# A change to a kernel

A Trainium2 kernel in Tile. Each change is traced through the code before it is run; then its result is given, and at the end why.

## The inputs

From the reference program:

~~~python
D_MODEL = 1024
BATCH = 1
SEQ = 2048
DEPTH = 1
CHUNK = 64
D_MLSTM = D_MODEL // 2
D_POOL = D_MODEL - D_MLSTM
N_HEADS = 4
HEAD_DIM = D_MLSTM // N_HEADS
CONV_WIDTH = 4
POOL_WINDOWS = (2, 4, 8, 16)
N_POOL_GROUPS = len(POOL_WINDOWS)
POOL_GROUP_DIM = D_POOL // N_POOL_GROUPS
N_EXPERT_GROUPS = 4
EXPERTS_PER_GROUP = 8
N_EXPERTS = N_EXPERT_GROUPS * EXPERTS_PER_GROUP
TOP_K = 2
D_EXPERT = D_MODEL // 2
MOE_BLOCK = 128
EPS = 1e-6
COL_U = 0
COL_V = COL_U + D_MLSTM
COL_O = COL_V + D_MLSTM
COL_I = COL_O + D_MLSTM
COL_F = COL_I + N_HEADS
COL_P = COL_F + N_HEADS
IN_COLS = COL_P + D_POOL
kernel_name = "hybrid_mlstm_pool_hmoe_block"
_drawn_inputs = setup_inputs
def setup_inputs(seed: int = 0) -> dict:
    key = jax.random.key(seed)
    ks = jax.random.split(key, 28)
    L = DEPTH
    def nrm(k, shape, scale):
        return jax.random.normal(k, shape, jnp.float32) * scale
    return {
        'x': nrm(ks[0], (BATCH, SEQ, D_MODEL), 1.0),
        'c': nrm(ks[1], (BATCH, D_MODEL), 1.0),
        'ada_w': nrm(ks[2], (L, D_MODEL, 6 * D_MODEL), D_MODEL ** -0.5),
        'ada_b': nrm(ks[3], (L, 6 * D_MODEL), 0.02),
        'norm1_g': 1.0 + nrm(ks[4], (L, D_MODEL), 0.02),
        'w_in': nrm(ks[5], (L, D_MODEL, IN_COLS), D_MODEL ** -0.5),
        'conv_w': nrm(ks[6], (L, CONV_WIDTH, D_MLSTM), CONV_WIDTH ** -0.5),
        'conv_b': nrm(ks[7], (L, D_MLSTM), 0.02),
        'w_q': nrm(ks[8], (L, N_HEADS, HEAD_DIM, HEAD_DIM), HEAD_DIM ** -0.5),
        'w_k': nrm(ks[9], (L, N_HEADS, HEAD_DIM, HEAD_DIM), HEAD_DIM ** -0.5),
        'b_igate': nrm(ks[10], (L, N_HEADS), 0.1),
        'b_fgate': jnp.linspace(3.0, 6.0, N_HEADS, dtype=jnp.float32)[None, :] + nrm(ks[11], (L, N_HEADS), 0.1),
        'mlstm_norm_g': 1.0 + nrm(ks[12], (L, D_MLSTM), 0.02),
        'mlstm_skip': 1.0 + nrm(ks[13], (L, D_MLSTM), 0.1),
        'w_pool': nrm(ks[14], (L, N_POOL_GROUPS, POOL_GROUP_DIM, POOL_GROUP_DIM), POOL_GROUP_DIM ** -0.5),
        'b_pool': nrm(ks[15], (L, D_POOL), 0.02),
        'pool_scale': 1.0 + nrm(ks[16], (L, D_POOL), 0.1),
        'w_out': nrm(ks[17], (L, D_MODEL, D_MODEL), D_MODEL ** -0.5),
        'norm2_g': 1.0 + nrm(ks[18], (L, D_MODEL), 0.02),
        'w_router_group': nrm(ks[19], (L, D_MODEL, N_EXPERT_GROUPS), D_MODEL ** -0.5),
        'b_router_group': nrm(ks[20], (L, N_EXPERT_GROUPS), 0.01),
        'w_router_expert': nrm(ks[21], (L, D_MODEL, N_EXPERTS), D_MODEL ** -0.5),
        'b_router_expert': nrm(ks[22], (L, N_EXPERTS), 0.01),
        'w_expert_gate': nrm(ks[23], (L, N_EXPERTS, D_MODEL, D_EXPERT), D_MODEL ** -0.5),
        'w_expert_up': nrm(ks[24], (L, N_EXPERTS, D_MODEL, D_EXPERT), D_MODEL ** -0.5),
        'w_expert_down': nrm(ks[25], (L, N_EXPERTS, D_EXPERT, D_MODEL), D_EXPERT ** -0.5),
        'final_g': 1.0 + nrm(ks[26], (D_MODEL,), 0.02),
    }
def setup_inputs(seed=0):
    import zlib
    import numpy as np
    out = dict(_drawn_inputs(seed))
    spreads = {}
    factors = {'b_igate': 200.0,
     'mlstm_norm_g': 3.791,
     'b_pool': 3.513,
     'b_router_group': 14.089,
     'b_router_expert': 15.047,
     'final_g': 21.64,
     'norm2_g': 2.682}
    for name, (base, spread) in spreads.items():
        noise = np.random.default_rng([zlib.crc32(name.encode()), seed]).standard_normal(out[name].shape)
        drawn = base * np.exp(spread * noise) if base else spread * noise
        out[name] = jnp.asarray(drawn.astype(out[name].dtype))
    for name, factor in factors.items():
        out[name] = (out[name] * factor).astype(out[name].dtype)
    return out
~~~

## The kernel

This version passes the check below. Parts that the changes do not touch are left out, as marked.

~~~python
from contextlib import ExitStack
import concourse.bass as bass
import concourse.tile as tile
from concourse import mybir
from concourse.bass import ds
from concourse._compat import with_exitstack
F32 = mybir.dt.float32
F32R = mybir.dt.float32r
BF16 = mybir.dt.bfloat16
I32 = mybir.dt.int32
AF = mybir.ActivationFunctionType
OP = mybir.AluOpType
AX = mybir.AxisListType
PSUM = bass.MemoryType.PSUM
DRAM = bass.MemoryType.DRAM
P = 128
T = 2048
D = 1024
# ... lines 19 to 21 left out
EPS = 1e-6
NE = 32
# ... lines 24 to 26 left out
KT = D // P
CH = 512
NT = CH // P
NC = T // CH
CAP = T
# ... lines 32 to 35 left out
NB = 3
SF = 2
SR = P // 2
# ... lines 39 to 41 left out
def row_ap(ap, n, parts=P):
    return bass.AP(tensor=ap.tensor, offset=ap.offset, ap=[[0, parts], [1, n]])
@with_exitstack
def body(ctx, tc, x, c, ada_w, ada_b, norm1_g, w_in, conv_w, conv_b, w_q, w_k, b_igate, b_fgate,
# ... lines 46 to 48 left out
    V, S, G, PE, SP = nc.vector, nc.scalar, nc.gpsimd, nc.tensor, nc.sync
    x2 = x.rearrange("b s d -> (b s) d")
    o2 = out.rearrange("b s d -> (b s) d")
    dram = ctx.enter_context(tc.tile_pool(name="dram", bufs=1, space=DRAM))
    acc = dram.tile([T, D], F32, name="acc")
    h2d = dram.tile([T, D], F32, name="h2d")
    table = dram.tile([NE * CAP, 2], F32, name="table")
    const = ctx.enter_context(tc.tile_pool(name="const", bufs=1))
    ident = const.tile([P, P], F32, name="ident")
    V.memset(ident, 1.0)
    G.affine_select(ident, ident, pattern=[[-1, P]], compare_op=OP.is_equal, fill=0.0, base=0, channel_multiplier=1)
    gfd = dram.tile([1, D], F32, name="gfd")
    mad = dram.tile([NC, NH, 2, NT, P], F32, name="mad")
    base_e = const.tile([P, NE], F32, name="base_e")
    G.iota(base_e, pattern=[[CAP, NE]], base=0, channel_multiplier=0, allow_small_or_imprecise_dtypes=True)
    carry = const.tile([P, NE], F32, name="carry")
    V.memset(carry, 0.0)
    slots = const.tile([P, NB, 2, NE], F32, name="slots")
    gts = [slots[:, b, 1, :] for b in range(NB)]
    gix = [const.tile([P, NE], I32, name=f"gix{b}") for b in range(NB)]
    six = [const.tile([P, NE], I32, name=f"six{b}") for b in range(NB)]
    lim = const.tile([P, NE], F32, name="lim")
    pay_l = const.tile([P, 2, 2, 2], F32, name="pay_l")
    si_l = const.tile([P, 2, 2], I32, name="si_l")
    place = const.tile([NE, NB, NE], F32, name="place")
# ... lines 74 to 80 stand in the diff
            G.iota(place[:, b, at], pattern=[[step, n]], base=first_rank, channel_multiplier=0,
                   allow_small_or_imprecise_dtypes=True)
    def full_at(q):
        return rank_at[q] < N_FULL
    def half_at(q):
        return N_FULL <= rank_at[q] < N_FULL + N_HALF
    def open_at(q):
        return q != NE - 1 and (rank_at[q] < OPEN_HALF or N_FULL + N_HALF <= rank_at[q] < OPEN_NONE or q < SF)
    ecol = const.tile([P, 1], F32, name="ecol")
    G.iota(ecol, pattern=[[0, 1]], base=0, channel_multiplier=1, allow_small_or_imprecise_dtypes=True)
    def indices(b, cols, pin=lambda i: i):
        tok = slots[:, b, 0, cols]
        pin(V.tensor_scalar(gix[b][:, cols], tok, float(T - 1), None, op0=OP.min))
        pin(V.tensor_copy(six[b][:, cols], tok))
    hx = ctx.enter_context(tc.tile_pool(name="hx", bufs=1))
# ... lines 96 to 99 left out
    def rsqrt(pool, v, shape, name, pin=lambda i: i):
        y = pool.tile(shape, F32, name=name)
        t = pool.tile(shape, F32, name=name + "_t")
        pin(V.tensor_scalar(y.bitcast(I32), v.bitcast(I32), -0.5, 1597463007.0, op0=OP.mult, op1=OP.add))
        for _ in range(3):
            pin(V.scalar_tensor_tensor(t, v, -0.5, y, op0=OP.mult, op1=OP.mult))
            pin(V.tensor_tensor(t, t, y, op=OP.mult))
            pin(V.scalar_tensor_tensor(y, t, 1.5, y, op0=OP.add, op1=OP.mult))
        return y
# ... lines 109 to 112 left out
    with ExitStack() as actx:
        ca = actx.enter_context(tc.tile_pool(name="ca", bufs=1))
        wk = actx.enter_context(tc.tile_pool(name="wk", bufs=2))
        small = actx.enter_context(tc.tile_pool(name="small", bufs=2))
# ... lines 117 to 134 left out
        S.dma_start(ab, bass.AP(tensor=ada_b.tensor, offset=ada_b.offset, ap=[[KT, P], [D, 2], [1, KT]]))
# ... lines 136 to 145 left out
        def ada_sum(six, a, slow=False):
            for j in range(KT):
                w = wk.tile([P, D], F32, name="adaw", tag="x1", bufs=NT)
                first(SP.dma_start(w, aw[:, j, six * D:(six + 1) * D]))
                sc = silc[:, j:j + 1]
                if slow:
                    S.activation(a if j == 0 else w, w, AF.Copy, scale=sc)
                    if j:
                        G.tensor_tensor(a, a, w, op=OP.add)
                elif j == 0:
# ... lines 156 to 159 left out
        def ada_col(six, dst, bias, g):
            a = wk.tile([P, D], F32, name="adaacc", tag="bcs", bufs=2)
            yield from ada_sum(six, a)
# ... lines 163 to 169 left out
        def ada_row(six, dst, g, slow=False):
            yield from ada_sum(six, dst, slow)
            for _ in range(6 if slow else 0):
                yield
            for hf in range(2):
                s = slice(hf * 512, hf * 512 + 512)
                b = wk.tile([P, 512], F32, name="adab", tag="xrh", bufs=3)
                SP.dma_start(b, row_ap(ada_b[0, six * D + hf * 512:six * D + hf * 512 + 512], 512))
# ... lines 178 to 213 left out
        hhs = [hx.tile([P, KT // 2, CH], F32R, name="hh", tag="h", bufs=4) for _ in range(2)]
        hls = [hx.tile([P, KT // 2, CH], F32R, name="hl", tag="h", bufs=4) for _ in range(2)]
# ... lines 216 to 236 left out
        def fetch(spec):
            kind, g, kh = spec
            ks = slice(kh * HK, (kh + 1) * HK)
            if kind == "w":
                raw = hx.tile([P, 2, 512], F32, name="wraw", tag=f"wraw{pos[0] % 2}")
                SP.dma_start(raw, w_out[0, kh * 2 * P:(kh + 1) * 2 * P, g * 512:g * 512 + 512]
                             .rearrange("(i p) n -> p i n", p=P))
            else:
                w = 264 if (kind, g) == ("v", 0) else 256
                raw = hx.tile([P, HK, w], F32, name="wraw", tag=f"wraw{pos[0] % 2}")
                c0 = cols_of[kind] + g * 256
                first(SP.dma_start(raw[:, :, 0:256], wi[:, ks, c0:c0 + 256]))
                if w == 264:
                    G.tensor_copy(raw[:, :, 256:264], wif[:, ks, :])
            raw_q.append(raw)
        def prepare():
            raw = raw_q.pop(0)
            hi = hx.tile(list(raw.shape), F32R, name="whi", tag="whi", bufs=2)
            lo = hx.tile(list(raw.shape), F32R, name="wlo", tag="wlo", bufs=2)
            for i in split(hi, lo, raw):
                first(i)
            unit_q.append((hi, lo))
# ... lines 259 to 319 left out
        def out_w(ch, hf, tiles, ss, need_y):
            cs = slice(hf * 512, hf * 512 + 512)
            t0, nt = tiles[0], len(tiles)
            tk = slice(t0 * P, (t0 + nt) * P)
            pb = [big([P, 512]) for _ in tiles]
            for n, kk in enumerate((2, 3, 0, 1)):
# ... lines 326 to 329 left out
                for i in range(2):
# ... lines 331 to 335 left out
                    ys.append((yh, yl))
# ... lines 337 to 346 left out
            for t in tiles:
                r = (ch * NT + t) * P
                xr = wk.tile([P, 512], F32, name="xrh", bufs=3)
                SP.dma_start(xr, x2[r:r + P, cs])
                if hf == 0:
                    x1s[ch, t] = wk.tile([P, D], F32, name="x1", bufs=NT)
                x1 = x1s[ch, t]
                V.tensor_tensor(x1[:, cs], pb[t - t0], gate_a[:, cs], op=OP.mult)
                (V if nt < NT or (hf and t % 2) else G).tensor_tensor(x1[:, cs], x1[:, cs], xr, op=OP.add)
                if hf:
                    SP.dma_start(acc[r:r + P, :], x1)
                junk = wk.tile([P, 512], BF16, name="junk2", tag="junk2", bufs=1)
                S.activation(junk, x1[:, cs], AF.Square, accum_out=ss[:, t:t + 1, hf:hf + 1])
            urgent.close()
        def make_hT(ch):
            ss = small.tile([P, NT], F32, name="ss1")
            xs = [xqs[ch, t] for t in range(NT)]
            for t in range(NT):
                junk = wk.tile([P, D], BF16, name="junk", tag="t2k", bufs=2)
                S.activation(junk, xs[t], AF.Square, accum_out=ss[:, t:t + 1])
            V.tensor_scalar(ss, ss, 1.0 / D, EPS, op0=OP.mult, op1=OP.add)
            rs = rsqrt(small, ss, [P, NT], "rs1")
# ... lines 369 to 575 left out
        def second(ch, ss2, tiles):
            t0, nt = tiles[0], len(tiles)
            last = ch == NC - 1 and tiles[-1] == NT - 1
            ss = small.tile([P, nt], F32, name="ss2s")
            V.tensor_tensor(ss, ss2[:, t0:t0 + nt, 0], ss2[:, t0:t0 + nt, 1], op=OP.add)
            V.tensor_scalar(ss, ss, 1.0 / D, EPS, op0=OP.mult, op1=OP.add)
            rs = rsqrt(small, ss, [P, nt], "rs2")
# ... lines 583 to 826 left out
        first(V.tensor_tensor(bps, bp, pscl, op=OP.mult))
# ... lines 828 to 839 left out
        G.affine_select(pen, pen, pattern=[[1, P]], compare_op=OP.is_ge, fill=1.0e30, base=0, channel_multiplier=-1)
        upper = ca.tile([P, P], BF16, name="upper")
        V.memset(upper, 1.0)
        G.affine_select(upper, upper, pattern=[[1, P]], compare_op=OP.is_gt, fill=0.0, base=0, channel_multiplier=-1)
# ... lines 844 to 848 left out
        G.iota(i32m, pattern=[[1, NE]], base=0, channel_multiplier=0, allow_small_or_imprecise_dtypes=True)
        i128 = ca.tile([P, P], F32, name="i128")
        G.iota(i128, pattern=[[1, P]], base=0, channel_multiplier=0, allow_small_or_imprecise_dtypes=True)
        iott = ca.tile([P, T // P], F32, name="iott")
        G.iota(iott, pattern=[[P, T // P]], base=0, channel_multiplier=1, allow_small_or_imprecise_dtypes=True)
# ... lines 854 to 859 left out
        first(V.memset(fill[:, :, 0:1], 2.0 * T))
# ... lines 861 to 865 left out
        for ch in range(NC):
            if ch:
                load_x(ch + 1)
            if ch == 0:
                ada = ada_rest()
                side.append(ada)
            else:
                side.append(second(ch - 1, ss2, range(NT)))
                if ch == NC - 1:
                    side.append(table_slots())
# ... lines 876 to 909 left out
            def need_y():
                finish(ml)
                if not done:
                    for _ in y_mul():
                        pass
                    done.append(1)
            done = []
            for tiles in groups(ch):
# ... lines 918 to 921 left out
                if ch == NC - 1:
                    side.append(second(ch, ss2, tiles))
# ... lines 924 to 926 left out
    def late_blocks(lp):
# ... lines 928 to 934 left out
        keep = tc.keep_in_program_order
        shut = [q for q in range(NE) if not open_at(q)]
        runs = []
        for q in shut:
            for r in runs:
                if half_at(q) == half_at(r[0]) and full_at(q) == full_at(r[0]) and (len(r) == 1 or q - r[-1] == r[1] - r[0]):
                    r.append(q)
                    break
            else:
                runs.append([q])
        runs = [(r, slice(r[0], r[-1] + 1, r[1] - r[0] if len(r) > 1 else 1)) for r in runs]
# ... lines 946 to 949 left out
        for b in range(1, CAP // P):
            for r, at in runs if b < NB else [(None, slice(0, NE))]:
                if r and b == 1 and full_at(r[0]):
                    continue
                least = P + SR if r and b == 1 and half_at(r[0]) else b * P
                keep(V.scalar_tensor_tensor(nb[:, at], cnts[0:1, at], float(least), nb[:, at], op0=OP.is_gt, op1=OP.add))
                yield
        keep(V.tensor_tensor_scan(inc, one, nb, 0.0, op0=OP.mult, op1=OP.add))
# ... lines 958 to 962 left out
        keep(V.tensor_reduce(ej, le, axis=AX.X, op=OP.add))
# ... lines 964 to 968 left out
        for r, at in runs:
            keep(V.memset(one[:, at], 2.0 if full_at(r[0]) else 1.0))
            yield
        keep(V.tensor_tensor(nb, nb, one, op=OP.add))
# ... lines 973 to 979 left out
        keep(V.tensor_reduce(jj, le, axis=AX.X, op=OP.add))
        yield
        keep(V.tensor_tensor(bj, bj, jj, op=OP.subtract))
# ... lines 983 to 991 left out
    with ExitStack() as mctx:
        cm = mctx.enter_context(tc.tile_pool(name="cm", reuse_waits="tile", bufs=1))
        wb = mctx.enter_context(tc.tile_pool(name="wb", reuse_waits="tile", bufs=2))
        ps = mctx.enter_context(tc.tile_pool(name="psm", reuse_waits="tile", bufs=2, space=PSUM))
        late = late_blocks(cm)
# ... lines 997 to 999 left out
        raws, units, xgs, loads = {}, {}, {}, []
        cnt_p = cm.tile([1, NE], I32, name="cnt_p")
        def load(e):
            if e >= NE:
                return
            if e < SF:
# ... lines 1006 to 1010 left out
            for m, src in enumerate((eg, eu)):
                for h in range(2):
                    raw = hx.tile([P, 4, 512], F32, name="eraw", tag="h", bufs=4)
                    loads.append(SP.dma_start(raw, src[:, h * 4:h * 4 + 4, :]))
                    raws[e, m, 2 * h], raws[e, m, 2 * h + 1] = raw[:, 0:2, :], raw[:, 2:4, :]
            for q in range(4):
                raw = hx.tile([P, 1, D], F32, name="eraw", tag="whi" if q < 2 else "wlo", bufs=2)
                loads.append(SP.dma_start(raw, ed[:, q:q + 1, :]))
                raws[e, 2, q] = raw
        keep = tc.keep_in_program_order
        on_pool = ((1, 1), (2, 1), (2, 3))
        def split_w(e, m, qs=range(4)):
# ... lines 1023 to 1025 left out
            for q in qs:
                bufs = 2 if m == 0 and q < 2 else 1
                hi = wb.tile([P, n, w], F32R, name="ehi", tag=f"ehi{m}{q}", bufs=bufs)
                lo = wb.tile([P, n, w], F32R, name="elo", tag=f"elo{m}{q}", bufs=bufs)
                i, j = split(hi, lo, raws[e, m, q], G if (m, q) in on_pool else V)
# ... lines 1031 to 1033 left out
        def gather(e, b, n=P):
            if e >= NE:
                return
            xg = xgs[e, 1] if b == 2 else hx.tile([P, D], F32, name="xg", tag=f"wraw{b}")
            keep(G.indirect_dma_start(out=xg[0:n], out_offset=None, in_=h2d[:, :], bounds_check=T - 1, oob_is_err=False,
                                      in_offset=bass.IndirectOffsetOnAxis(ap=gix[b][0:n, e:e + 1], axis=0)))
            xgs[e, b] = xg
        def gather_further(e):
            if e < NE and full_at(e):
                gather(e, 1)
            elif e < NE and half_at(e):
                gather(e, 1, SR)
        def x_t(e, b):
            xg = xgs[e, b]
            n = "" if b == 0 else "i"
            xh = wb.tile([P, KT, P], F32R, name="xh" + n, bufs=1)
            xl = wb.tile([P, KT, P], F32R, name="xl" + n, bufs=1)
            for q in range(2):
                p_ = ps.tile([P, 4, P], F32, name="pxt", tag="pxt", bufs=2)
                for j in range(4):
                    PE.transpose(p_[:, j, :], xg[:, q * 4 + j::KT], ident)
                s = slice(q * 4, q * 4 + 4)
                keep(S.activation(xh[:, s, :], p_, AF.Copy))
                keep(V.tensor_tensor(xl[:, s, :], p_, xh[:, s, :].bitcast(F32), op=OP.subtract))
            return xh, xl
# ... lines 1059 to 1062 left out
        class Block:
            def __init__(self, e, b, x):
                self.e, self.b, (self.xh, self.xl) = e, b, x
                self.pg = ps.tile([P, DE], F32, name="pg", bufs=1)
                self.a = wb.tile([P, DE], F32, name="act", bufs=1)
                self.ah = wb.tile([P, 4, P], F32R, name="ah", bufs=1)
                self.al = wb.tile([P, 4, P], F32R, name="al", bufs=1)
                self.pus, self.py, self.y = {}, {}, None
            def gate(self, k0=0, k1=KT):
                for k in range(k0, k1):
                    hi, lo = units[self.e, 0, k // 2]
                    mm3(self.pg, self.xh[:, k, :], self.xl[:, k, :], hi[:, k % 2, :], lo[:, k % 2, :], k == 0, k == KT - 1)
            def silu(self):
                keep(S.activation(self.a, self.pg, AF.Silu))
            def up(self, h, k0=0, k1=KT):
                if k0 == 0:
                    self.pus[h] = ps.tile([P, 256], F32, name="pu", bufs=2)
                cs = slice(h * 256, h * 256 + 256)
                for k in range(k0, k1):
                    hi, lo = units[self.e, 1, k // 2]
                    mm3(self.pus[h], self.xh[:, k, :], self.xl[:, k, :], hi[:, k % 2, cs], lo[:, k % 2, cs], k == 0,
                        k == KT - 1)
            def gated(self, h):
                cs = slice(h * 256, h * 256 + 256)
                keep(V.tensor_tensor(self.a[:, cs], self.a[:, cs], self.pus[h], op=OP.mult))
            def turn(self, h):
                p_ = ps.tile([P, 2, P], F32, name="pat", bufs=1)
                for j in range(2):
                    PE.transpose(p_[:, j, :], self.a[:, (2 * h + j) * P:(2 * h + j + 1) * P], ident)
                s = slice(2 * h, 2 * h + 2)
                keep(S.activation(self.ah[:, s, :], p_, AF.Copy))
                keep(V.tensor_tensor(self.al[:, s, :], p_, self.ah[:, s, :].bitcast(F32), op=OP.subtract))
            def down(self, k, hf):
                if hf not in self.py:
                    self.py[hf] = ps.tile([P, 512], F32, name=f"py{hf}", bufs=1)
                hi, lo = units[self.e, 2, k]
                cs = slice(hf * 512, hf * 512 + 512)
                mm3(self.py[hf], self.ah[:, k, :], self.al[:, k, :], hi[:, 0, cs], lo[:, 0, cs], k == 0, k == 3)
            def weigh(self, hf):
                if self.y is None:
                    self.y = wb.tile([P, D], F32, name="y", bufs=1)
                cs = slice(hf * 512, hf * 512 + 512)
                keep(V.scalar_tensor_tensor(self.y[:, cs], self.py[hf], gts[self.b][:, self.e:self.e + 1], gate_f[:, cs],
                                            op0=OP.mult, op1=OP.mult))
            def add(self):
                keep(G.indirect_dma_start(out=acc[:, :], in_=self.y, in_offset=None, bounds_check=T - 1, oob_is_err=False,
# ... lines 1109 to 1116 stand in the diff
                self.pus, self.py, self.as_ = {}, {}, None
# ... lines 1118 to 1124 stand in the diff
            def mm2(self, out_, a, bh, bl, first, last):
                PE.matmul(out_, a, bh, start=first, stop=False)
                PE.matmul(out_, a, bl, start=False, stop=last)
            def added(self, out_, p_):
                keep(S.activation(out_, p_[SR:P, :], AF.Copy))
                keep(V.tensor_tensor(out_, p_[0:SR, :], out_, op=OP.add))
            def gate(self):
                self.pg = ps.tile([P, DE], F32, name="pgs", tag="py0", bufs=1)
                for k in range(KT):
                    hi, lo = units[self.e, 0, k // 2]
                    self.mm2(self.pg, self.xs[:, k, :], hi[:, k % 2, :], lo[:, k % 2, :], k == 0, k == KT - 1)
            def silu(self):
                for h in range(2):
                    cs = slice(h * 256, h * 256 + 256)
                    self.added(self.a[:, cs], self.pg[:, cs])
                for h in range(2):
                    cs = slice(h * 256, h * 256 + 256)
                    keep(S.activation(self.a[:, cs], self.a[:, cs], AF.Silu))
            def up(self, h, k0=0, k1=KT):
                if k0 == 0:
                    self.pus[h] = ps.tile([P, 256], F32, name="pu", bufs=2)
                cs = slice(h * 256, h * 256 + 256)
                for k in range(k0, k1):
                    hi, lo = units[self.e, 1, k // 2]
                    self.mm2(self.pus[h], self.xs[:, k, :], hi[:, k % 2, cs], lo[:, k % 2, cs], k == 0, k == KT - 1)
            def gated(self, h):
                cs = slice(h * 256, h * 256 + 256)
                t_ = self.y[:, cs]
                self.added(t_, self.pus[h])
                keep(V.tensor_tensor(self.a[:, cs], self.a[:, cs], t_, op=OP.mult))
            def turn(self, h):
                if self.as_ is None:
                    self.as_ = wb.tile([P, 4, P], F32R, name="ahl", tag="ah", bufs=1) if self.within else \
                        hx.tile([P, 4, P], F32R, name="ahl", tag="wraw1")
                p_ = ps.tile([P, 2, SR], F32, name="pas", tag="pat", bufs=1)
                for j in range(2):
                    PE.transpose(p_[:, j, :], self.a[:, (2 * h + j) * P:(2 * h + j + 1) * P], ident[0:SR, 0:SR])
                s = slice(2 * h, 2 * h + 2)
                keep(S.activation(self.as_[:, s, 0:SR], p_, AF.Copy))
                keep(V.tensor_tensor(self.as_[:, s, SR:P], p_, self.as_[:, s, 0:SR].bitcast(F32), op=OP.subtract))
            def down(self, k, hf):
                if hf not in self.py:
                    self.py[hf] = ps.tile([P, 512], F32, name="pys", tag=f"py{hf}", bufs=1)
                hi, lo = units[self.e, 2, k]
                cs = slice(hf * 512, hf * 512 + 512)
                self.mm2(self.py[hf], self.as_[:, k, :], hi[:, 0, cs], lo[:, 0, cs], k == 0, k == 3)
# ... lines 1171 to 1177 stand in the diff
                                          out_offset=bass.IndirectOffsetOnAxis(ap=self.at[0:SR, self.e:self.e + 1], axis=0),
                                          compute_op=OP.add))
        def core(e, b, x, after=lambda m: None):
            A = Block(e, b, x)
            A.gate()
            A.silu()
            after("silu")
            A.up(0)
            A.gated(0)
            after("up0")
            A.up(1, 0, KT // 2)
            A.turn(0)
            A.up(1, KT // 2, KT)
            A.gated(1)
            after("up1")
            for hf in range(2):
                A.down(0, hf)
            A.turn(1)
            after("turn")
            for hf in range(2):
                A.down(1, hf)
            after("down")
            for k in (2, 3):
                for hf in range(2):
                    A.down(k, hf)
# ... lines 1203 to 1210 stand in the diff
            H.silu()
            H.up(0)
            H.gated(0)
            H.up(1, 0, KT // 2)
            H.turn(0)
            H.up(1, KT // 2, KT)
            H.gated(1)
            H.down(0, 0)
            H.down(0, 1)
            H.down(1, 0)
            H.turn(1)
            H.down(1, 1)
            for hf in range(2):
                for k in (2, 3):
                    H.down(k, hf)
                H.weigh(hf)
# ... lines 1227 to 1233 stand in the diff
            A.gate(KT // 2, KT)
            A.silu()
            H.gate()
            after("silu")
            A.up(0)
            A.gated(0)
            H.silu()
            A.up(1)
            A.gated(1)
            after("up0")
            H.up(0, 0, KT // 2)
            A.turn(0)
            H.up(0, KT // 2, KT)
            H.gated(0)
            A.turn(1)
            H.up(1)
            H.gated(1)
            after("up1")
            for k in range(4):
                A.down(k, 0)
            H.turn(0)
            A.weigh(0)
            after("turn")
            for k in range(2):
                A.down(k, 1)
            H.turn(1)
            for k in (2, 3):
                A.down(k, 1)
            A.weigh(1)
            A.add()
            after("down")
            for hf in range(2):
                for k in range(4):
                    H.down(k, hf)
                H.weigh(hf)
            H.add()
        dyn = slice(SF, NE)
        of_order = {}
        def rank():
            t_ = wb.tile([NE, 4 + NB, NE], F32, name="key", tag="xli", bufs=1)
            key, eye, gt, col, pl = t_[:, 0, :], t_[:, 1, :], t_[:, 2, :], t_[:, 3, :], t_[:, 4:, :]
            cb = wb.tile([NE, P], F32, name="cntb", tag="xhi", bufs=1)
            one = ident[0:NE, 0:NE]
            keep(V.scalar_tensor_tensor(key, carry[0:NE, :], float(NE * T), base_e[0:NE, :], op0=OP.mult, op1=OP.subtract))
            keep(V.tensor_scalar(key[:, 0:SF], base_e[0:NE, 0:SF], -1.0, -float(NE * T), op0=OP.mult, op1=OP.add))
            keep(V.tensor_tensor(eye, key, one, op=OP.mult))
            keep(V.tensor_reduce(col[:, 0:1], eye, axis=AX.X, op=OP.add))
            keep(V.tensor_scalar(gt, key, col[:, 0:1], None, op0=OP.is_gt))
            keep(V.tensor_reduce(col[:, 1:2], gt, axis=AX.X, op=OP.add))
            keep(V.tensor_scalar(pl, place, col[:, 1:2], None, op0=OP.is_equal))
            keep(V.tensor_tensor(eye, carry[0:NE, :], one, op=OP.mult))
            keep(V.tensor_reduce(col[:, 2:3], eye, axis=AX.X, op=OP.add))
# ... lines 1286 to 1294 left out
        def placed():
# ... lines 1296 to 1299 left out
            for b in range(NB):
                r = slice(b * NE, (b + 1) * NE)
                keep(V.tensor_scalar(trow[r, :], p_[r, 1, 0:1], float(CAP // P), float(b), op0=OP.mult, op1=OP.add))
        trow = cm.tile([NB * NE, 1], I32, name="trow")
        def fetch_slots():
            tb = hx.tile([NB * NE, 2 * P], F32, name="tb", tag="wraw0")
            keep(G.indirect_dma_start(out=tb, out_offset=None, in_=table.rearrange("(r p) k -> r (p k)", p=P),
                                      in_offset=bass.IndirectOffsetOnAxis(ap=trow, axis=0)))
            of_order["tb"] = tb
        def turn_slots():
            tb = of_order["tb"]
            tp = ps.tile([P, 2, NB * NE], F32, name="ptb", tag="pat", bufs=1)
            for i in range(2):
                PE.transpose(tp[:, i, :], tb[:, i::2], ident[:NB * NE, :NB * NE])
# ... lines 1314 to 1318 left out
        six_h = cm.tile([P, NE], I32, name="six_h")
        def place_further():
            for b in range(1, NB):
                indices(b, dyn, keep)
            keep(V.tensor_scalar(lim[:, dyn], cnts[:, dyn], float(P + SR), 2.0 * T, op0=OP.is_gt, op1=OP.mult))
            keep(V.tensor_tensor(six_h[:, dyn], lim[:, dyn], slots[:, 1, 0, dyn], op=OP.add))
        fg, rows_ = [], []
        def fetch_rows(t_):
            r = len(rows_) * P
            SP.dma_start(t_, acc[r:r + P, :])
            rows_.append(t_)
        def squares(xs):
            ss = cm.tile([P, len(xs)], F32, name="ssf", bufs=2)
            for i, x_ in enumerate(xs):
                jf = hx.tile([P, D], BF16, name="jf", tag="wraw0")
                keep(S.activation(jf, x_, AF.Square, accum_out=ss[:, i:i + 1]))
            return ss
        def roots(ss, n):
            keep(V.tensor_scalar(ss, ss, 1.0 / D, EPS, op0=OP.mult, op1=OP.add))
            return rsqrt(cm, ss, [P, n], "rsf", keep)
        def scaled(x_, rs, i):
            keep(V.scalar_tensor_tensor(x_, x_, rs[:, i:i + 1], fg[0], op0=OP.mult, op1=OP.mult))
        def norm_rows(i, parts=(0, 1, 2)):
            xs = rows_[i:i + 4]
            if 0 in parts:
                sums_of[i] = squares(xs)
            if 1 in parts:
                roots_of[i] = roots(sums_of[i], 4)
            for j in ((0, 1) if 1 in parts else ()) + ((2, 3) if 2 in parts else ()):
# ... lines 1348 to 1372 stand in the diff
                SP.dma_start(fg[0], row_ap(final_g, D))
                for q in range(2):
                    for part in ("ehi", "elo"):
                        fetch_rows(wb.tile([P, D], F32, name="xf", tag=f"{part}0{q}", bufs=2))
                for _ in range(4):
# ... lines 1378 to 1392 stand in the diff
        gather(0, 0)
        split_w(0, 0, (0, 1))
        x0 = x_t(0, 0)
        gather(1, 0)
        for _ in last_scatter[0]:
            pass
        for e in range(NE):
            if e == 1:
                turn_slots()
                place_slots()
                gather(SF, 0)
            split_w(e, 0, (2, 3))
            if e < SF:
                gather(e, 1)
            elif not open_at(e):
# ... lines 1408 to 1411 left out
            def own(m, e=e):
                if m == "silu":
                    split_w(e, 2, (0, 1))
                elif m == "up0":
                    split_w(e, 2, (3, 2) if half_at(e) else (2,))
                elif m == "up1" and not half_at(e):
                    split_w(e, 2, (3,))
            def following(m, e=e, nxt=nxt):
                if m == "up1":
                    split_w(e + 1, 0, (0,))
                elif m == "turn":
                    if e == 0:
                        placed()
                    if e + 1 < NE:
                        nxt.append(x_t(e + 1, 0))
                    if e + 2 != SF:
                        gather(e + 2, 0)
                    if e:
                        next(late, None)
                elif m == "down":
                    split_w(e + 1, 0, (1,))
                if e == 0:
                    order_first(m)
# ... lines 1435 to 1441 stand in the diff
            def order_first(m):
                if m == "silu":
                    rank()
                elif m == "up1":
                    ranked()
                elif m == "down":
                    fetch_slots()
            if full_at(e):
                x1 = []
                def first_then(m, own=own, e=e, x1=x1):
# ... lines 1452 to 1459 stand in the diff
                core(e, 0, x0, both)
            if open_at(e):
                with ExitStack() as after_loads:
                    after_loads.enter_context(tc.issue_after(loads[-1].ins))
                    lds, (cnt,) = nc.values_load_multi_w_load_instructions(
                        (cnt_i if e < SF else cnt_p)[0:1, e:e + 1], min_val=0, max_val=CAP, bass_reorder=False)
                for i in lds:
# ... lines 1467 to 1474 stand in the diff
                        third()
                if full_at(e):
                    with tc.If(cnt > 2 * P):
                        third()
                elif half_at(e):
                    with tc.If(cnt > P + SR):
                        gather(e, 1)
                        second_and_third()
                else:
                    with tc.If(cnt > P):
                        if e >= SF:
                            gather(e, 1)
# ... lines 1487 to 1503 stand in the diff
    with tc.If(n_late > 0):
        with ExitStack() as lctx:
            lb = lctx.enter_context(tc.tile_pool(name="lb", bufs=1))
            lw = lctx.enter_context(tc.tile_pool(name="lw", bufs=2))
            ps = lctx.enter_context(tc.tile_pool(name="psl", bufs=1, space=PSUM))
            gate_l = lb.tile([P, D], F32, name="gate_l")
            SP.dma_start(gate_l, bass.AP(tensor=gfd.tensor, offset=gfd.offset, ap=[[0, P], [1, D]]))
            wgr = w_eg[0].rearrange("e (p j) n -> e p (j n)", j=KT)
            wur = w_eu[0].rearrange("e (p j) n -> e p (j n)", j=KT)
            wdr = w_ed[0].rearrange("e (p j) n -> e p (j n)", j=4)
            tbl = table.rearrange("(e b p) k -> (e b) p k", b=CAP // P, p=P)
            with tc.For_i(0, n_late, 1) as j:
# ... lines 1516 to 1525 left out
                V.tensor_scalar(tf, sl[:, 0:1], float(T - 1), None, op0=OP.min)
                V.tensor_copy(gi, tf)
                xg = lb.tile([P, D], F32, name="lxg")
                G.indirect_dma_start(out=xg, out_offset=None, in_=h2d[:, :],
                                     in_offset=bass.IndirectOffsetOnAxis(ap=gi[:, 0:1], axis=0))
                xh = lb.tile([P, KT, P], F32R, name="lxh")
                xl = lb.tile([P, KT, P], F32R, name="lxl")
                for q in range(2):
                    p_ = ps.tile([P, 4, P], F32, name="lpx")
                    for i in range(4):
                        PE.transpose(p_[:, i, :], xg[:, q * 4 + i::KT], ident)
                    s = slice(q * 4, q * 4 + 4)
                    S.activation(xh[:, s, :], p_, AF.Copy)
                    V.tensor_tensor(xl[:, s, :], p_, xh[:, s, :].bitcast(F32), op=OP.subtract)
# ... lines 1540 to 1547 left out
                for m, src in enumerate((wgr, wur)):
                    for k in range(KT):
                        hi, lo = part(src, k, 512)
                        PE.matmul(pgu[m], xh[:, k, :], hi, start=k == 0, stop=False)
                        PE.matmul(pgu[m], xh[:, k, :], lo, start=False, stop=False)
                        PE.matmul(pgu[m], xl[:, k, :], hi, start=False, stop=k == KT - 1)
# ... lines 1554 to 1557 left out
                for i in range(4):
                    PE.transpose(p_[:, i, :], a[:, i::4], ident)
# ... lines 1560 to 1564 left out
                for hf in range(2):
                    cs = slice(hf * 512, hf * 512 + 512)
# ... lines 1567 to 1572 left out
                    V.scalar_tensor_tensor(y[:, cs], py, sl[:, 1:2], gate_l[:, cs], op0=OP.mult, op1=OP.mult)
                G.indirect_dma_start(out=acc[:, :], out_offset=bass.IndirectOffsetOnAxis(ap=si[:, 0:1], axis=0),
                                     in_=y, in_offset=None, bounds_check=T - 1, oob_is_err=False,
                                     compute_op=OP.add)
        with ExitStack() as fctx:
            fp = fctx.enter_context(tc.tile_pool(name="fp", reuse_waits="tile", bufs=3))
            fg = fp.tile([P, D], F32, name="fg", bufs=1)
            S.dma_start(fg, row_ap(final_g, D))
            for t0 in range(0, T // P, 2):
                n = 2
                xt_ = fp.tile([P, n, D], F32, name="xf", bufs=4)
                SP.dma_start(xt_, acc[t0 * P:(t0 + n) * P, :].rearrange("(a p) d -> p a d", p=P))
                ss = fp.tile([P, n], F32, name="ssf")
                for i in range(n):
                    jf = fp.tile([P, D], BF16, name="jf", bufs=2)
                    S.activation(jf, xt_[:, i, :], AF.Square, accum_out=ss[:, i:i + 1])
                V.tensor_scalar(ss, ss, 1.0 / D, EPS, op0=OP.mult, op1=OP.add)
                rs = rsqrt(fp, ss, [P, n], "rsf")
                for i in range(n):
                    V.scalar_tensor_tensor(xt_[:, i, :], xt_[:, i, :], rs[:, i:i + 1], fg, op0=OP.mult, op1=OP.mult)
                S.dma_start(o2[t0 * P:(t0 + n) * P, :].rearrange("(a p) d -> p a d", p=P), xt_)
# ... lines 1594 to 1598 left out
def kernel(**inputs):
# ... lines 1600 to 1606 left out
    for name in _INS:
        a = _np.ascontiguousarray(inputs[name])
        arrays[f"in_{name}_dram"] = a
        args.append(nc.dram_tensor(f"in_{name}_dram", a.shape, _mybir.dt.from_np(a.dtype), kind="ExternalInput").ap())
    for i, (shape, dtype) in enumerate(_OUTS):
        dt = _mybir.dt.from_np(_np.dtype(dtype))
        args.append(nc.dram_tensor(f"out_{i}_dram", shape, dt, kind="ExternalOutput").ap())
# ... lines 1614 to 1617 left out
~~~

## The check

Each version is built for the chip and then run in the instruction-level simulator with its race detector on. The run must end, and the outputs must be finite and agree with the reference within bounds. A version can fail by a data race, a semaphore race, a deadlock, NaN or inf, wrong values, a read of memory that it has not written, or a refusal by the build. The simulator fills memory that was never written with NaN and refuses most reads of bytes that still belong to an earlier tile. Tile gives a tile its slot at its first write; tiles of one tag take their slots in the order in which the code first writes them, while other ready work may be reordered; a deadlock over slots is found when the kernel is built.

## Change 1, to the kernel above

~~~diff
--- before.py
+++ after.py
@@ -74,7 +74,8 @@
     n_dyn = NE - SF
     rank_at = [n_dyn + i for i in range(SF)] + [0] * n_dyn
     for at, n, first_rank, step in ((slice(0, SF), SF, n_dyn, 1), (slice(SF, NE, 2), n_dyn // 2, n_dyn // 2, 1),
-                                    (slice(SF + 1, NE, 4), (n_dyn + 2) // 4, 0, 1),
+                                    (slice(SF + 1, SF + 14, 4), 4, 0, 1), (slice(SF + 17, NE - 1, 4), 3, 5, 1),
+                                    (slice(NE - 1, NE), 1, 4, 1),
                                     (slice(SF + 3, NE, 4), n_dyn // 4, n_dyn // 2 - 1, -1)):
         rank_at[at] = [first_rank + step * i for i in range(n)]
         for b in range(NB):
@@ -1109,8 +1110,8 @@
                                           out_offset=bass.IndirectOffsetOnAxis(ap=six[self.b][:, self.e:self.e + 1], axis=0),
                                           compute_op=OP.add))
         class Half:
-            def __init__(self, e, at, within):
-                self.e, self.at, self.within = e, at, within
+            def __init__(self, e, b, at, within):
+                self.e, self.b, self.at, self.within = e, b, at, within
                 self.xs = wb.tile([P, KT, P], F32R, name="xs", tag="xhi", bufs=1)
                 self.y = wb.tile([SR, D], F32, name="ys", tag="xli", bufs=1)
                 self.a = self.y[:, 512:1024]
@@ -1118,7 +1119,7 @@
             def turn_x(self, i):
                 p_ = ps.tile([P, 4, SR], F32, name="pxs", tag="pxt", bufs=2)
                 for j in range(4):
-                    PE.transpose(p_[:, j, :], xgs[self.e, 1][0:SR, i * 4 + j::KT], ident[0:SR, 0:SR])
+                    PE.transpose(p_[:, j, :], xgs[self.e, self.b][0:SR, i * 4 + j::KT], ident[0:SR, 0:SR])
                 s = slice(i * 4, i * 4 + 4)
                 keep(S.activation(self.xs[:, s, 0:SR], p_, AF.Copy))
                 keep(V.tensor_tensor(self.xs[:, s, SR:P], p_, self.xs[:, s, 0:SR].bitcast(F32), op=OP.subtract))
@@ -1171,7 +1172,7 @@
             def weigh(self, hf):
                 cs = slice(hf * 512, hf * 512 + 512)
                 self.added(self.y[:, cs], self.py[hf])
-                keep(V.scalar_tensor_tensor(self.y[:, cs], self.y[:, cs], gts[1][0:SR, self.e:self.e + 1],
+                keep(V.scalar_tensor_tensor(self.y[:, cs], self.y[:, cs], gts[self.b][0:SR, self.e:self.e + 1],
                                             gate_f[0:SR, cs], op0=OP.mult, op1=OP.mult))
             def add(self):
                 keep(G.indirect_dma_start(out=acc[:, :], in_=self.y, in_offset=None, bounds_check=T - 1, oob_is_err=False,
@@ -1203,8 +1204,9 @@
             for hf in range(2):
                 A.weigh(hf)
             A.add()
-        def half_core(e):
-            H = Half(e, six[1], True)
+            return A.y
+        def half_core(e, b):
+            H = Half(e, b, six[b], True)
             for i in range(2):
                 H.turn_x(i)
             H.gate()
@@ -1227,7 +1229,7 @@
             H.add()
         def joint_core(e, x, after):
             A = Block(e, 0, x)
-            H = Half(e, six_h, False)
+            H = Half(e, 1, six_h, False)
             A.gate(0, KT // 2)
             for i in range(2):
                 H.turn_x(i)
@@ -1348,25 +1350,22 @@
                 scaled(xs[j], roots_of[i], j)
                 SP.dma_start(o2[(i + j) * P:(i + j + 1) * P, :], xs[j])
         sums_of, roots_of = {}, {}
-        again = {}
-        def fetch_again(b, n=P):
+        again, last_y = {}, []
+        def fetch_again(b):
             q = NE - 1
-            x_ = again[b] = wb.tile([P, D], F32, name="xa", tag=("xh", "y")[b], bufs=1)
-            keep(G.indirect_dma_start(out=x_[0:n], out_offset=None, in_=acc[:, :], bounds_check=T - 1, oob_is_err=False,
-                                      in_offset=bass.IndirectOffsetOnAxis(ap=gix[b][0:n, q:q + 1], axis=0)))
-        def norm_again(b, n=P):
+            x_ = again[b] = wb.tile([P, D], F32, name="xa", tag=("xh", "xl")[b], bufs=1)
+            keep(G.indirect_dma_start(out=x_, out_offset=None, in_=acc[:, :], bounds_check=T - 1, oob_is_err=False,
+                                      in_offset=bass.IndirectOffsetOnAxis(ap=gix[b][:, q:q + 1], axis=0)))
+        def norm_again(b):
+            x_ = again[b]
+            keep(V.tensor_tensor(x_, x_, last_y[b], op=OP.add))
+            scaled(x_, roots(squares([x_]), 1), 0)
+        def store_again(b):
             q = NE - 1
-            x_ = again[b]
-            ss = cm.tile([P, 1], F32, name="ssa", bufs=2)
-            jf = hx.tile([P, D], BF16, name="jf", tag="wraw0")
-            keep(S.activation(jf[0:n], x_[0:n], AF.Square, accum_out=ss[0:n]))
-            keep(V.tensor_scalar(ss[0:n], ss[0:n], 1.0 / D, EPS, op0=OP.mult, op1=OP.add))
-            rs = rsqrt(cm, ss[0:n], [n, 1], "rsa", keep)
-            keep(V.scalar_tensor_tensor(x_[0:n], x_[0:n], rs, fg[0][0:n], op0=OP.mult, op1=OP.mult))
-            keep(G.indirect_dma_start(out=o2, out_offset=bass.IndirectOffsetOnAxis(ap=six[b][0:n, q:q + 1], axis=0),
-                                      in_=x_[0:n], in_offset=None, bounds_check=T - 1, oob_is_err=False))
-        def last_hook(m):
-            if m == "silu":
+            keep(G.indirect_dma_start(out=o2, out_offset=bass.IndirectOffsetOnAxis(ap=six[b][:, q:q + 1], axis=0),
+                                      in_=again[b], in_offset=None, bounds_check=T - 1, oob_is_err=False))
+        def last_hook(b, m):
+            if (b, m) == (0, "silu"):
                 for _ in late:
                     pass
                 fg.append(cm.tile([P, D], F32, name="fg", tag="lle"))
@@ -1378,15 +1377,26 @@
                     t_ = hx.tile([P, 2, D], F32, name="xf", tag="h", bufs=4)
                     for i in range(2):
                         fetch_rows(t_[:, i, :])
-            elif m == "up1":
+            elif (b, m) == (0, "up1"):
                 for tag in ("whi", "wlo"):
                     for _ in range(2):
                         fetch_rows(hx.tile([P, D], F32, name="xf", tag=tag, bufs=2))
+                for i in range(2):
+                    fetch_again(i)
+            elif (b, m) == (0, "down"):
                 norm_rows(0, (0, 1))
-            elif m == "turn":
+            elif (b, m) == (1, "silu"):
                 norm_rows(0, (2,))
-            elif m == "down":
                 norm_rows(4, (0,))
+            elif (b, m) == (1, "up0"):
+                norm_rows(4, (1, 2))
+            elif (b, m) == (1, "up1"):
+                norm_rows(8, (0,))
+            elif (b, m) == (1, "turn"):
+                norm_rows(8, (1,))
+            elif (b, m) == (1, "down"):
+                norm_rows(8, (2,))
+                norm_again(0)
         load(0)
         gate_f = cm.tile([P, D], F32, name="gate_f")
         SP.dma_start(gate_f, bass.AP(tensor=gfd.tensor, offset=gfd.offset, ap=[[0, P], [1, D]]))
@@ -1435,7 +1445,7 @@
                 elif e == 1 and m == "up0":
                     place_further()
                 if e == NE - 1:
-                    last_hook(m)
+                    last_hook(1, m)
             def both(m, own=own, following=following):
                 own(m)
                 following(m)
@@ -1452,8 +1462,11 @@
                     own(m)
                     if m == "turn":
                         x1.append(x_t(e, 1))
-                core(e, 0, x0, first_then)
-                core(e, 1, x1[0], following)
+                    if m == "down" and open_at(e):
+                        gather(e, 2)
+                    if e == NE - 1:
+                        last_hook(0, m)
+                last_y[:] = [core(e, 0, x0, first_then), core(e, 1, x1[0], following)]
             elif half_at(e):
                 joint_core(e, x0, both)
             else:
@@ -1467,8 +1480,12 @@
                     if i.ins.engine != mybir.EngineType.SP:
                         keep(i)
                 def third(e=e):
-                    gather(e, 2)
-                    core(e, 2, x_t(e, 2))
+                    if not full_at(e):
+                        gather(e, 2)
+                    with tc.If(cnt > 2 * P + SR) as more:
+                        core(e, 2, x_t(e, 2))
+                    with more.Else():
+                        half_core(e, 2)
                 def second_and_third(e=e):
                     core(e, 1, x_t(e, 1))
                     with tc.If(cnt > 2 * P):
@@ -1487,17 +1504,15 @@
                         with tc.If(cnt > P + SR) as more:
                             second_and_third()
                         with more.Else():
-                            half_core(e)
+                            half_core(e, 1)
             if e >= SF and open_at(e):
                 gather_further(e + 1)
             x0 = nxt[0] if nxt else None
-        fetch_again(0)
-        fetch_again(1, SR)
-        norm_rows(4, (1, 2))
-        norm_rows(8)
-        norm_rows(12)
-        norm_again(0)
-        norm_again(1, SR)
+        norm_rows(12, (0, 1))
+        norm_again(1)
+        norm_rows(12, (2,))
+        for b in range(2):
+            store_again(b)
         for _ in late:
             pass
     n_late = nc.values_load(lst[0:1, 2 * NE:2 * NE + 1], min_val=0, max_val=NE)
~~~

### Trace

1. Hunks in order.
 - Rank layout: the odd experts `slice(SF+1, NE, 4)` are split into three slices. This touches `rank_at` and `place`.
 - `Half` takes `b`. `turn_x` reads `xgs[self.e, self.b]` and `weigh` reads `gts[self.b]`.
 - `core` returns `A.y`; `half_core(e, b)` and `joint_core` follow the new signature.
 - `fetch_again` has tags "xh"/"xl" instead of "xh"/"y" and always takes 128 rows. `norm_again` adds `last_y[b]`, and the store is split off as `store_again`.
 - `last_hook(b, m)` is spread over two cores, with new `norm_rows` places.
 - `following` calls `last_hook(1, m)`.
 - In the full branch, `first_then` gathers block 2 early and calls `last_hook(0, m)`; `last_y[:] = [...]` takes both results.
 - `third` chooses between `core` and `half_core` at `cnt > 2 * P + SR`.
 - The tail is `norm_rows(12, ...)`, `norm_again(1)` and two `store_again` calls.

2. Ranks, with `n_dyn` = 30. `slice(3, 16, 4)` gives 3, 7, 11, 15, so n = 4 with ranks 0..3. `slice(19, 31, 4)` gives 19, 23, 27, so n = 3 with ranks 5, 6, 7. `slice(31, 32)` gives rank 4. `slice(5, 32, 4)` gives 5..29, seven items with ranks 14 down to 8. The even slice has 15 items with ranks 15..29. Every rank from 0 to 29 occurs once, and each `rank_at[at] = [...]` has matching length. The iota over one column, `[[1, 1]]`, is in bounds. The permutation is whole.

3. Which branch does expert 31 take? `N_FULL` stands in a left-out line. The new code fills `last_y` only under `full_at(e)` and issues `last_hook(0, ...)` only there, so the design has rank 4 < `N_FULL`. Expert 3 (rank 0), 7, 11 and 15 (rank 3) are then full as well. Expert 31 is shut in any case by `q != NE - 1`. If 31 were not full, `fg` would be empty when the hook needs it, which would be a failure of another kind; the intended value is taken here.

4. `third`: for a full open expert, `first_then` calls `gather(e, 2)` at "down" of core 0. `xg = xgs[e, 1] if b == 2` reuses the block 1 tile. Its last reader is `x_t(e, 1)`, traced at "turn", which comes before "down". The gather is therefore a tracked write after read. It stands unconditionally before the `If`, so both arms see written rows. For a non-full expert, `if not full_at(e): gather(e, 2)` covers it. For the experts from `SF` on, `six[2]` and `gts[2]` come from `place_further` and `slots`.

5. `half_core(e, 2)`: the count is in (256, 320], so 64 rows suffice. `Half` reads `xgs[e, 2][0:SR]`, set by `xgs[e, b] = xg`. `within` = True takes "ahl" from tag "ah" in `wb`, leaving wraw1 alone. Nothing fails here.

6. `fetch_again` at (0, "up1") for e = 31: the tags are "xh" and "xl", one slot each. The holders are the tiles of `x_t(31, 0)`. The last reads of those are in `A.up(1, KT // 2, KT)`, traced before `after("up1")`. Block 1 takes "xhi"/"xli" because of `n = "i"`, and `e + 1 < NE` is false, so nothing asks for "xh" again. The two gathers read `acc` after every add of experts 0..30 in trace order and before both adds of 31, which is why `last_y` must be added later. The slot question closes on the `"" if b == 0 else "i"` line.

7. Now `norm_again(0)`. It runs from `last_hook(1, "down")`, that is, from `following("down")` inside `core(31, 1, x1[0], following)`. It reads `last_y[0]`. Who set that entry, and when? The only writer is
`last_y[:] = [core(e, 0, x0, first_then), core(e, 1, x1[0], following)]`.
Python evaluates the whole list on the right before it assigns. While the second `core` runs, the result of `core(31, 0)` sits in the unfinished list and `last_y` is unchanged. It is not empty: the statement ran at experts 3, 7, 11 and 15 (and at 19, 23 or 27 if `N_FULL` is larger). With `N_FULL` = 5, `last_y[0]` at that time is the `y` tile of expert 15, block 0. No IndexError stops the trace.

8. What does that read do to the slots? `self.y = wb.tile([P, D], F32, name="y", bufs=1)` is one slot for tag "y". Call the tiles Y(15,0), Y(15,1), Y(16,0) and so on. A tile's release depends on all of its accessors. The accessors of Y(15,0) are the two `weigh` writes, the `add` DMA, and now `keep(V.tensor_tensor(x_, x_, last_y[b], op=OP.add))` traced at expert 31.
 - Y(15,1) gets its slot at its first write, `weigh(0)` of core(15, 1), which needs Y(15,0) released.
 - That release needs the VectorE add at expert 31.
 - The add is wrapped in `keep`, as is the `weigh` of core(15, 1), so the add stands behind it in program order on VectorE.
 - Even without `keep`, the add needs `x_`, gathered from `acc` after the adds of experts 15..30, and core(15, 1)'s own add needs Y(15,1).
This is a cycle: weigh(15,1) waits for the release, the release for the add at 31, and the add for weigh(15,1). It does not depend on the data or on a choice of schedule.

9. Could the earlier tile be in another slot? The fetch used to take tag "y" for b = 1; now it takes "xl", so "y" is used by `Block` only, with bufs = 1 throughout. `Half` uses "xli". No second slot appears in printed code. If a later full expert is the previous writer (23, say), the same cycle forms between its blocks 0 and 1.

10. Would the intended object have worked? Y(31,0) would be read at "down" of core 1, before the first `A.weigh` of that core, so one slot would do. That shows why the order was chosen, but the object read is not that tile. Were the build to let the stale handle through, the slot would hold Y(31,0)'s bytes at that point, or the read would be refused. The stated rule on releases points to the cycle instead.

11. Remaining places. `norm_again(1)` runs after the assignment, so `last_y[1]` is Y(31,1), legal and live. Both inputs of the add are [P, D] F32 in SBUF at partition 0, so they share a quadrant. `scaled(x_, roots(squares([x_]), 1), 0)` has shapes [P, 1], and each `ss` column is written by `accum_out`. `norm_rows(8, (0,))`, `(1,)` and `(2,)` come in order with their sums and roots set before use. `store_again` follows the row stores in trace order, with `o2` overlaps tracked. For `n_late > 0`, both adds of 31 still reach `acc`.

12. Weighing: the one fault found is the stale `last_y[0]` in `norm_again(0)`, held back by the late assignment. It stretches an expert-15 tile's life over sixteen experts in a one-slot tag. The expected first symptom is a slot deadlock while the kernel is being built. A refused read of a dead tile is the next possibility, wrong values after that.

Verdict before the run: it deadlocks (chance of passing: 4 in 100).

### Result

The version deadlocked.

~~~text
DeadlockException: Deadlock detected!
Tile xg_16850 (needed by I-16853, InstDMACopy from kernel.py::1039) is waiting for a slot of tag 'wraw1' of pool 'hx' (bufs=1); all of that tag's slots are held by xg_15996.
Tile xg_17031 (needed by I-17034, InstDMACopy from kernel.py::1039) is waiting for a slot of tag 'wraw0' of pool 'hx' (bufs=1); all of that tag's slots are held by xg_16537.
Tile ehi_16842 (needed by I-16844, InstActivation from kernel.py::111) is waiting for a slot of tag 'ehi02' of pool 'wb' (bufs=1); all of that tag's slots are held by ehi_16210.
Tile y_16564 (needed by I-16565, InstTensorScalarPtr from kernel.py::1106) is waiting for a slot of tag 'y' (without tag= or offset=, a tile's tag is its name) of pool 'wb' (bufs=1); all of that tag's slots are held by y_16412.
Tile eraw_16882 (needed by I-16883, InstDMACopy from kernel.py::1015) is waiting for a slot of tag 'h' of pool 'hx' (bufs=4); all of that tag's slots are held by eraw_16246, eraw_16248, eraw_16250, eraw_16880.
If the tiles on a line above must be live at the same time, raise bufs= for their tag or give some of them another tag.
  line 1629, in kernel: with _tile.TileContext(nc) as tc:
~~~

## Trying a fix

Steps 7 and 8 found it: y_16564, first written by line 1106's `weigh`, waits for y_16412, held by stale `last_y[0]`. The xg, ehi and eraw lines likely follow. The tail repeats the slip: `norm_again(1)` needs `rsf` before `norm_rows(12, (2,))` last reads it.

~~~diff
--- before.py
+++ after.py
@@ -1467,5 +1467,6 @@
                     if e == NE - 1:
                         last_hook(0, m)
-                last_y[:] = [core(e, 0, x0, first_then), core(e, 1, x1[0], following)]
+                last_y[:] = [core(e, 0, x0, first_then)]
+                last_y.append(core(e, 1, x1[0], following))
             elif half_at(e):
                 joint_core(e, x0, both)
@@ -1510,6 +1511,6 @@
             x0 = nxt[0] if nxt else None
         norm_rows(12, (0, 1))
+        norm_rows(12, (2,))
         norm_again(1)
-        norm_rows(12, (2,))
         for b in range(2):
             store_again(b)
~~~

Expert 31's block 0 result is now stored before core 1 starts, and its `y` is read before core 1's first `weigh`, so one slot serves. In the tail, the last reads of `roots_of[12]` now precede the next `rsf` in the one-slot `cm` pool. No tile or space is added. Left-out lines around `split_w`, and the early row fetches that the first deadlock could have hidden, remain the main risk. Chance of passing: 85 in 100.

The patched version passed the check.

The run confirms that the two hunks together pass; the patched version was not run on a chip. The patch cures the fault for the check. The `rsf` hunk was not tested alone, so its cycle is read from the code. "The tail repeats the slip" is loose: it is also a slot cycle, but with no stale handle. The patch gives up the place of `norm_again(1)` between the two parts of `norm_rows(12, ...)`. A separate tag for the `rsf` tile of `norm_again` would keep it. That the xg, ehi and eraw waits follow from the first is likely, not shown.

## Why change 1 failed

A tile's release depends on all its accessors. With `bufs=1`, the next tile of the tag must wait for the last of them.

Before the change `norm_again` worked only on its own gathered rows. Those of block 1 took tag "y", but only after the last block, so no block's `y` was held past its own add.

The second cycle falls under the same rule. `norm_rows(12, (0, 1))` makes an `rsf` tile in `cm`, a pool with `bufs=1`, and `norm_rows(12, (2,))` still reads it. `norm_again(1)`, traced between them, wants a new `rsf`, and `keep` holds the later reads behind its first write. Before the change the name `"rsa"` and the whole call `norm_rows(12)` kept the two apart.

On a chip. The build stops while the instructions are being ordered, so no program exists and nothing reaches a chip.

The trace in hindsight. The verdict before the run was right. Steps 7 and 8 decided it, and the slot wait on tag 'y' settles step 10's doubt between a refused read and a cycle. The message names no expert: that the stale tile is expert 15's rests on the left-out `N_FULL`, as steps 7 and 9 allow.

One omission: step 11 looked at `scaled(x_, roots(squares([x_]), 1), 0)` for shapes and for the writes of `ss` only. It did not count the `rsf` slot across `norm_rows(12, (0, 1))`, `norm_again(1)` and `norm_rows(12, (2,))`, so step 12's "one fault found" left a second slot cycle unseen. The patched version has neither cycle.

To carry over. When a callback traced inside a call reads a list filled from that call's results, check which tile handle the list holds at that moment. When work is inserted between two parts of a split helper, count the live tiles of each tag that both use against its `bufs`.
